# A change to a kernel

A Trainium2 kernel in Tile. Each change is traced through the code before it is run; then its result is given, and at the end why.

## The inputs

From the reference program:

~~~python
D_MODEL = 1024
BATCH = 1
SEQ = 512
DEPTH = 1
HEAD_DIM = 64
RWKV_HEADS = 4
RWKV_N = 64
RWKV_W = RWKV_HEADS * RWKV_N
RWKV_DECAY_RANK = 64
RWKV_AAA_RANK = 64
RWKV_GATE_RANK = 128
RWKV_LN_EPS = 64e-5
MLSTM_HEADS = 4
MLSTM_DV = 64
MLSTM_DK = 32
MLSTM_W = MLSTM_HEADS * MLSTM_DV
MLSTM_CONV = 4
MLSTM_CHUNK = 64
GATE_SOFTCAP = 15.0
SWA_Q_HEADS = 4
SWA_KV_HEADS = 2
SWA_WINDOW = 128
SWA_W = SWA_Q_HEADS * HEAD_DIM
SWA_KV_W = SWA_KV_HEADS * HEAD_DIM
FOX_HEADS = 4
FOX_W = FOX_HEADS * HEAD_DIM
ATTN_BLOCK = 128
REL_BUCKETS = 32
REL_MAX_DIST = 128
D_FF = 2816
FFN_CONV = 3
NORM_EPS = 1e-6
RWKV_SPLITS = (RWKV_W, RWKV_W, RWKV_W, RWKV_DECAY_RANK, RWKV_AAA_RANK, RWKV_GATE_RANK)
MLSTM_SPLITS = (2 * MLSTM_HEADS * MLSTM_DK, MLSTM_W, MLSTM_W, MLSTM_HEADS, MLSTM_HEADS)
SWA_SPLITS = (SWA_W, SWA_KV_W, SWA_KV_W)
FOX_SPLITS = (FOX_W, FOX_W, FOX_W, FOX_HEADS)
GROUP_SPLITS = (sum(RWKV_SPLITS), sum(MLSTM_SPLITS), sum(SWA_SPLITS), sum(FOX_SPLITS))
CHUNK = 64
def setup_inputs(seed=0):
    out = dict(first_inputs(seed))
    for name, value in second_inputs(seed + 1).items():
        if name != "x":
            out[name + "_2"] = value
    return out
def setup_inputs(seed=0):
    import zlib
    import numpy as np
    out = dict(_drawn_inputs(seed))
    spreads = {}
    factors = {'rwkv_w_up': 3.314,
     'rwkv_ln_b': 5.078,
     'mlstm_conv_b': 2.866,
     'mlstm_b_i': 8.0,
     'swa_sinks': 8.0,
     'ffn_conv_b': 4.006,
     'ffn1_norm_2': 8.0,
     'mix_norm_2': 3.45,
     'b_a_2': 61.751,
     'gla_out_norm_2': 64.0,
     'ffn2_norm_2': 31.92,
     'final_norm_2': 7.455}
    for name, (base, spread) in spreads.items():
        noise = np.random.default_rng([zlib.crc32(name.encode()), seed]).standard_normal(out[name].shape)
        drawn = base * np.exp(spread * noise) if base else spread * noise
        out[name] = jnp.asarray(drawn.astype(out[name].dtype))
    for name, factor in factors.items():
        out[name] = (out[name] * factor).astype(out[name].dtype)
    return out
~~~

## The kernel

This version passes the check below. Parts that the changes do not touch are left out, as marked.

~~~python
import math
from contextlib import ExitStack
import numpy as np
import concourse.bass as bass
import concourse.tile as tile
from concourse import mybir
F32 = mybir.dt.float32
F32R = mybir.dt.float32r
AF = mybir.ActivationFunctionType
ALU = mybir.AluOpType
AX = mybir.AxisListType
PSUM = bass.MemoryType.PSUM
P = 128
T = 512
DM = 1024
KD = DM // P
# ... lines 17 to 19 left out
ALL, LEFT, RIGHT = slice(0, T), slice(0, T // 2), slice(T // 2, T)
class Core:
# ... lines 22 to 28 left out
        self.wst = pool("wst", 3)
# ... lines 30 to 47 left out
    def pc(self, name, i=0, n=1):
        o = self.pcol[name] + i
        return self.par[:, o:o + n]
    def cc(self, name):
        o, n = self.ccol[name]
        return self.con[:, o:o + n]
    def bc(self, name):
        o, n = self.bcol[name]
        return self.byt[:, o:o + n]
    def chunk_sums(self, out, x):
        self.nc.vector.tensor_tensor_scan(out, self.bc("reset"), x, 0.0, op0=ALU.mult, op1=ALU.add)
    def psum(self, name="acc"):
        return self.acc.tile([P, T], F32, tag="acc", name=name)
    def split(self, hi, lo, src, eng="act"):
# ... lines 62 to 67 left out
    def stage(self, src):
        n = src.shape[1]
        st = self.wst.tile([P, 1024], F32, tag="st", name="st")[:, :n]
# ... lines 71 to 74 left out
    def weights(self, src, hold=None):
        nc = self.nc
        n = src.shape[1]
        st = self.stage(src)
        if hold is None:
            hi = self.whi.tile([P, 1024], F32R, tag="hi", name="hi")[:, :n]
            lo = self.wlo.tile([P, 1024], F32R, tag="lo", name="lo")[:, :n]
            self.split(hi, lo, st)
            return lambda i: (hi[:, i * P:(i + 1) * P], lo[:, i * P:(i + 1) * P])
        for q in range(0, n, 512):
            r = slice(0, min(512, n - q))
            self.split(hold[q // 512][:, r], hold[2 + q // 512][:, r], st[:, q:min(q + 512, n)])
        c = lambda i: slice(i % 4 * P, i % 4 * P + P)
        return lambda i: (hold[i // 4][:, c(i)], hold[2 + i // 4][:, c(i)])
    def mm3(self, ps, w, act, i, start, stop):
        for _ in self.mm3_steps(ps, w, act, i, start, stop):
            pass
    def mm3_steps(self, ps, w, act, i, start, stop):
        nc = self.nc
        (wh, wl), (ah, al) = w(i), act(i)
        nc.tensor.matmul(ps, wh, ah, start=start, stop=False)
        yield
        nc.tensor.matmul(ps, wl, ah, start=False, stop=False)
        yield
        nc.tensor.matmul(ps, wh, al, start=False, stop=stop)
        yield
    def mm(self, ps, w, act, order, start=True, stop=True):
        for n, i in enumerate(order):
            self.mm3(ps, w, act, i, start and n == 0, stop and n == len(order) - 1)
    def h_act(self, cols=slice(0, T)):
        return lambda i: (self.hh[:, i, cols], self.hl[:, i, cols])
    def newton(self, y, v):
        V = self.nc.vector
# ... lines 108 to 111 left out
        V.scalar_tensor_tensor(y, t, 1.5, y, op0=ALU.add, op1=ALU.mult)
# ... lines 113 to 115 left out
    def squares(self, part, src, first, cols=ALL, eng=None):
# ... lines 117 to 123 left out
    def rms(self, cols=ALL, psum=None, rc=None):
        nc, psum = self.nc, psum or self.psum
        j0, j1 = cols.start // P, cols.stop // P
        n = j1 - j0
        pc = psum("rms_pc")
# ... lines 129 to 143 left out
    def next_rms(self, psum=None):
        nc = self.nc
        self.new_sums()
        for m in range(KD):
            part = 0 if m in (0, 2, 4) else 1
            self.squares(part, self.x[:, m, :], m < 2, eng=None if part else nc.gpsimd)
        self.rc = self.tmp.tile([P, 4], F32, tag="rc", name="rc", bufs=1)
        pb = self.rms(psum=psum, rc=self.rc)
        self.r = self.tmp.tile([P, T], F32, tag="rms_r", name="rms_r", bufs=1)
        nc.scalar.copy(self.r, pb)
    def head_rsqrt(self, psum, sq, nh, mul, add, low=None, more=None, meanwhile=lambda: None):
# ... lines 155 to 157 left out
        pc = psum("hr_pc")
# ... lines 159 to 176 left out
        for i in range(n):
            pb = psum("hr_pb")
            for j in range(4):
                for a in range(nh):
                    o = (j * n + i) * nh + a
                    nc.tensor.matmul(pb[a * w:(a + 1) * w, j * P:(j + 1) * P],
                                     rc[:, o:o + 1].to_broadcast([P, w]),
                                     self.cc("ident"), start=True, stop=True)
            yield pb
    def prenorm_tile(self, gname, m, cols=ALL):
        nc = self.nc
        g = self.pc(gname, m)
        nc.scalar.activation(self.hh[:, m, cols], self.x[:, m, cols], AF.Copy, scale=g)
        nc.vector.scalar_tensor_tensor(self.hl[:, m, cols], self.x[:, m, cols], g,
                                       self.hh[:, m, cols].bitcast(F32),
                                       op0=ALU.mult, op1=ALU.subtract)
    def prenorm_half(self, gname):
        def between(cols):
            for m in range(KD):
                self.prenorm_tile(gname, m, cols)
        return between
    def project(self, w_ap, idx, psum=None):
        w = self.weights(w_ap[idx])
        ps = (psum or self.psum)("proj")
# ... lines 201 to 206 stand in the diff
            if n + 1 < len(jobs):
# ... lines 208 to 214 stand in the diff
        pool = lambda n, **k: ctx.enter_context(c.tc.tile_pool(name=name + n, bufs=1, **k))
        self.sp = pool("s")
        self.pp = ctx.enter_context(c.tc.tile_pool(name=name + "p", bufs=6, space=PSUM))
        self.turn = 0
    def psum(self, name="ps"):
        return self.pp.tile([P, T], F32, tag="ps", name=name)
    def slot(self, tag, dtype=F32):
        return self.sp.tile([P, T], dtype, tag=tag, name=tag)
    def small(self, tag, shape):
        return self.sp.tile(shape, F32, tag=tag, name=tag)
    def scratch(self, n=T):
        self.turn = (self.turn + 1) % 8
        return self.sp.tile([P, T + 2], F32, tag=f"t{self.turn}", name="t")[:, 0:n]
    def hold(self, tags):
        return [self.slot(t, F32R) for t in tags]
    def post(self, m, ps, cols, gname, last):
        c = self.c
        if m == 0 and cols.start == 0:
            self.yt = [None] * KD
            c.new_sums()
        c.squares(int(last), ps[:, cols], m == 0 or last, cols)
        if cols.start == 0:
            self.yt[m] = self.slot(f"{self.ytag}{m}")
        c.nc.scalar.activation(self.yt[m][:, cols], ps[:, cols], AF.Copy, scale=c.pc(gname, m))
    def residual(self, cols, gnext):
        c = self.c
        V = c.nc.vector
        r = c.rms(cols)
        for m in range(KD):
            t, x = self.yt[m][:, cols], c.x[:, m, cols]
            V.tensor_mul(t, t, r)
            V.tensor_add(x, x, t)
            c.prenorm_tile(gnext, m, cols)
    LEAD_HOLD = [[], [], [f"h{q}" for q in range(4)]]
    def lead_weights(self, w_up, idx, holds=LEAD_HOLD):
        return [self.c.weights(w_up[i], self.hold(h) if h else None) for i, h in zip(idx, holds)]
# ... lines 251 to 262 stand in the diff
    def out_proj(self, w_out, act, order, holds, emit, between, after, started={}):
        c = self.c
        ws = {}
        for m in range(KD):
            if m in started:
                emit(m, started[m], ALL)
            elif m < KD - len(holds):
                ps = self.psum()
                c.mm(ps, c.weights(w_out[m]), act(ALL), order)
                emit(m, ps, ALL)
            else:
                ws[m] = c.weights(w_out[m], self.hold(holds[m - KD + len(holds)]))
        res = after()
        pss = {m: self.psum() for m in ws}
        for cols in (LEFT, RIGHT):
            for m, w in ws.items():
                c.mm(pss[m][:, cols], w, act(cols), order)
                emit(m, pss[m], cols)
            between(cols)
        return res
    def up(self, w_up, gate, ready):
        c = self.c
        V = c.nc.vector
        self.fh, self.fl = [None] * MF, [None] * MF
# ... lines 287 to 301 left out
    def down_tile(self, w_down, m, ps, cols, ws=()):
# ... lines 303 to 317 left out
    def down(self, w_down, emit, between, after=lambda: None):
# ... lines 319 to 349 left out
        nc.scalar.activation(s, s, AF.Gelu_apprx_tanh, bias=c.pc("ffn_conv_b", m))
# ... lines 351 to 364 left out
class Rwkv:
    def __init__(self, c, ctx, w_in, dram):
        self.c, self.w_in, self.dram = c, w_in, dram
# ... lines 368 to 372 left out
        self.st = None
    def psum(self, name="ps"):
        return self.psm.tile([P, T], F32, tag="ps", name=name)
    def cpsum(self, name):
        return self.psc.tile([P, T], F32, tag="pc", name=name)
# ... lines 378 to 382 left out
    def prepare(self, ready, wa_up, g_up, load):
        c = self.c
        nc, V, A, PE = c.nc, c.nc.vector, c.nc.scalar, c.nc.tensor
        psum, full = self.psum, self.full
# ... lines 387 to 402 left out
        self.up = self.t1.tile([P, 256], F32, tag="up", name="up")
# ... lines 404 to 409 left out
        ar, sg, aa, kk, eb, sq = [], [], [], [], [], []
        for p in range(2):
            pw = psum("pw")
            PE.matmul(pw, self.up[0:64, p * P:(p + 1) * P], z[6][0:64, :], start=True, stop=True)
            ar.append(self.t1.tile([P, 2, T], F32, tag=f"ar{p}", name=f"ar{p}"))
            sg.append(ar[p][:, 0, :])
            A.activation(sg[p], pw, AF.Sigmoid, bias=c.pc("rwkv_w0", p))
            pa = psum("pa")
# ... lines 418 to 427 left out
        self.dec = self.t1.tile([P, 2, 8], F32, tag="dec", name="dec")
        yield
        cs = []
        for p in range(2):
# ... lines 432 to 438 left out
            A.activation(sg[p], sg[p], AF.Exp, scale=-K0)
            V.scalar_tensor_tensor(sg[p], kk[p], -1.0, sg[p], op0=ALU.mult, op1=ALU.mult)
            A.activation(cs[p], cs[p], AF.Exp, scale=K0)
# ... lines 442 to 445 left out
        self.ar, self.al, self.be, self.ka, self.rh, self.z = ar, sg, kk, aa, eb, z
        for p in range(2):
            A.activation(aa[p], aa[p], AF.Identity, scale=c.pc("rwkv_k_a", p),
                         bias=one_ka[:, p:p + 1])
            V.tensor_mul(aa[p], aa[p], z[2 + p])
            V.tensor_mul(eb[p], eb[p], z[p])
            nc.gpsimd.tensor_mul(z[p], z[p], aa[p])
            V.tensor_mul(aa[p], aa[p], cs[p])
        self.blocks = {}
        yield
        self.invert()
# ... lines 457 to 463 stand in the diff
        for p in range(2):
            brk = c.tmp.tile([P, T], F32, tag="rms_sq", name="brk")[:, 0:P]
            c.nc.scalar.activation(brk, c.cc("bones"), AF.Copy, scale=c.pc("rwkv_r_k", p))
            pb = self.psum("pb")
            c.nc.tensor.matmul(pb, brk, self.z[p], start=True, stop=True)
            c.nc.vector.tensor_mul(self.z[p], pb, self.z[4 + p])
    def invert(self):
        c = self.c
        nc, V, A, PE = c.nc, c.nc.vector, c.nc.scalar, c.nc.tensor
        self.lt = self.t1.tile([P, 4, 2, 2, P], F32, tag="lt", name="lt")
        for jj in range(2):
            pl = [self.psum("pl") for _ in range(2)]
            for a in range(2):
                for p in range(2):
                    for h in range(2):
                        r, j = slice(64 * h, 64 * h + 64), 2 * jj + a
                        tj = slice(j * P, (j + 1) * P)
                        PE.matmul(pl[h][:, (2 * a + p) * P:(2 * a + p + 1) * P], self.be[p][r, tj],
                                  self.al[p][r, tj], start=True, stop=True)
# ... lines 483 to 491 left out
        blk = self.work()[:, 0:256]
        nc.sync.dma_start(blk, down.rearrange("b (s e) -> (b s) e", s=16))
        blk = blk.rearrange("p (k i) -> p k i", k=16)
# ... lines 495 to 506 left out
    def local(self, j):
        c = self.c
        nc, V, A, PE = c.nc, c.nc.vector, c.nc.scalar, c.nc.tensor
        psum = self.psum
        tj = slice(j * P, (j + 1) * P)
# ... lines 512 to 514 left out
        for b in range(8):
            r = slice(16 * b, 16 * b + 16)
            nc.sync.dma_start(ttr[r, :, r], self.inv[b, j].rearrange("(s i k) -> i s k", s=8, i=16))
        tok, pm = [], self.pm[j % 2]
        for p in range(2):
            pt = psum("pt")
            for q, src in enumerate((self.al[p], self.be[p], self.ka[p], self.z[4 + p])):
                PE.transpose(pt[:, q * P:(q + 1) * P], src[:, tj], c.cc("ident"))
# ... lines 523 to 543 stand in the diff
            pairs = lambda t: t.rearrange("p (a b) -> p a b", b=n)
            first, second = slice(0, n // 2), slice(n // 2, n)
            for p in range(2):
                xs = self.xs[p]
                px = psum("px")
                for h in range(2):
                    PE.matmul(pairs(px[:, h * P:(h + 1) * P])[:, :, first], self.lt[:, j, h, p, :],
                              pairs(ttr[:, 4 * h + 2 * p, :])[:, :, first], start=True, stop=True)
                A.copy(pairs(xs)[:, :, first], pairs(px[:, 0:256])[:, :, first])
                py = psum("py")
                for h in range(2):
                    x, tt = xs[:, h * P:(h + 1) * P], ttr[:, 4 * h + 2 * p + 1, :]
                    if lev < 5:
                        PE.matmul(pairs(py[:, h * P:(h + 1) * P])[:, :, first], tt,
                                  pairs(x)[:, :, first], start=True, stop=True)
                    PE.matmul(pairs(py[:, (2 + h) * P:(3 + h) * P])[:, :, second], x,
                              pairs(tt)[:, :, second], start=True, stop=True)
                for w, r in ((0, first), (1, second)):
                    if lev == 5 and w == 0:
# ... lines 563 to 569 stand in the diff
        zw = []
        for p in range(2):
            pgv = psum("pgv")
            for h in range(2):
                PE.matmul(pgv[:, h * 64:(h + 1) * 64], pm[2 * p + h][:, 1, :],
                          tok[p][:, 3, h * 64:(h + 1) * 64], start=True, stop=True)
            gv = tile_([P, P], f"gv{p}", 1)
            A.copy(gv, pgv[:, 0:P])
# ... lines 578 to 584 left out
            zw.append(tile_([P, 2, P], f"zw{p}"))
            A.copy(zw[p], pz[:, 0:256].rearrange("p (a b) -> p a b", a=2))
        self.blocks[j] = tok, pm, zw
    def chain(self, j):
        c = self.c
        nc, V, A, PE = c.nc, c.nc.vector, c.nc.scalar, c.nc.tensor
        tok, pm, zw = self.blocks.pop(j)
        if self.st is None:
            self.st = self.t2.tile([P, 2, P], F32, tag="st", name="st", bufs=3)
            nc.gpsimd.memset(self.st, 0.0)
        us = [self.t2.tile([P, P], F32, tag=f"u{p}", name=f"u{p}", bufs=1) for p in range(2)]
        before = []
        for ch in range(2):
            r = slice(64 * ch, 64 * ch + 64)
            st = self.st
# ... lines 600 to 604 left out
            pst = self.cpsum("pst")
            sn = self.t2.tile([P, 2, P], F32, tag="st", name="st", bufs=3)
# ... lines 607 to 616 left out
        py = self.cpsum("py")
# ... lines 618 to 647 left out
        nc, V, A, PE = c.nc, c.nc.vector, c.nc.scalar, c.nc.tensor
# ... lines 649 to 663 left out
class Mixers:
    def __init__(self, c, ctx, w_in, spare):
        self.c, self.w_in = c, w_in
# ... lines 667 to 673 left out
    def psum(self, name="ps"):
        return self.psm.tile([P, T], F32, tag="ps", name=name)
    def tile(self, shape, tag, bufs=1):
        return self.mp.tile(shape, F32, tag=tag, name=tag, bufs=bufs)
    def scratch(self):
        return self.tile([P, T + 3], "g", 2)[:, 0:T]
    def values(self, n):
        c = self.c
        ps = c.project(self.w_in, n)
        t = self.scratch()
        c.nc.vector.tensor_mul(t, ps, c.r)
        pt = self.psum("pt")
        for j in range(4):
            c.nc.tensor.transpose(pt[:, j * P:(j + 1) * P], t[:, j * P:(j + 1) * P], c.cc("ident"))
        return pt.rearrange("p (a b) -> p a b", a=4)
    def gates(self):
        c = self.c
        V, A, PE = c.nc.vector, c.nc.scalar, c.nc.tensor
        ps = c.project(self.w_in, 19)
# ... lines 693 to 696 left out
        A.activation(th, u, AF.Tanh, scale=1.0 / 15.0)
# ... lines 698 to 700 left out
        A.activation(th, th, AF.Exp, scale=-1.0)
        A.activation(th, th, AF.Ln, bias=1.0)
        V.scalar_tensor_tensor(th, u, 0.0, th, op0=ALU.min, op1=ALU.subtract)
# ... lines 704 to 710 left out
        e, self.guard, self.top = th[0:R, :], self.tile([P, T], "A"), self.tile([P, T], "B")
# ... lines 712 to 716 left out
        A.activation(guard, guard, AF.Exp, scale=-1.0)
        pc = self.psum("pc")
# ... lines 719 to 725 left out
        nc, V, A = c.nc, c.nc.vector, c.nc.scalar
        self.qk = []
# ... lines 728 to 749 left out
    def mlstm_head(self, h):
        c = self.c
        V, A, PE = c.nc.vector, c.nc.scalar, c.nc.tensor
        off = [0, 512, 896, 1152, 1280]
        four = lambda t: t.rearrange("p (a b) -> p a b", a=4)
        hr, row = slice(32 * h, 32 * h + 32), slice(32 * h, 32 * h + 1)
        q, k = self.qk
        pm = self.psum("pm")
# ... lines 758 to 761 left out
        for i in range(4):
            bias = self.e[:, 4 * i + h:4 * i + h + 1]
            A.activation(ex[:, off[i]:off[i] + P], dg[:, i, :], AF.Exp, bias=bias, scale=-1.0)
            if i < 3:
                A.activation(ex[:, off[i] + P:off[i + 1]], pm[:, (i + 1) * P:T], AF.Exp,
                             bias=bias, scale=-1.0)
# ... lines 768 to 787 left out
        V, A = c.nc.vector, c.nc.scalar
# ... lines 789 to 810 left out
        ps = self.psum()
        nc.tensor.matmul(ps[0:4, 0:383], rl, ht, start=True, stop=True)
        row = self.tile([P, T], "A")[0:4, 0:383]
# ... lines 814 to 817 left out
    def window_inputs(self, scr):
        c = self.c
        V, A = c.nc.vector, c.nc.scalar
        self.bias = self.tile([P, 4, 256], "swb")
# ... lines 822 to 825 left out
        for n, f in ((12, 0.125), (13, 0.125), (14, 1.0)):
            ps = c.project(self.w_in, n)
            self.sq.append(self.tile([P, T], f"sw{n}"))
# ... lines 829 to 832 left out
    def window_block(self, j):
        c = self.c
        V, A, PE = c.nc.vector, c.nc.scalar, c.nc.tensor
        k0 = P if j == 0 else 0
        tj = slice(j * P, (j + 1) * P)
        sv = self.tile([P, 1280], "H")[:, 0:1024].rearrange("p (a b c) -> p a b c", a=2, b=2)
        for kv in range(2):
# ... lines 840 to 859 left out
            pt = self.psum("pt").rearrange("p (a b) -> p a b", a=2)
# ... lines 861 to 866 left out
            po = self.psum("po")
# ... lines 868 to 874 left out
        nc, V, A = c.nc, c.nc.vector, c.nc.scalar
# ... lines 876 to 898 left out
    def fox_block(self, p, j, out):
        c = self.c
        V, A, PE = c.nc.vector, c.nc.scalar, c.nc.tensor
        n = (j + 1) * P
        wt = []
        for g in range(2):
# ... lines 905 to 914 left out
            pt = self.psum("pt")
# ... lines 916 to 919 left out
        po = self.psum("po")
# ... lines 921 to 925 left out
    def steps(self, scr, rel, hot, out):
# ... lines 927 to 940 left out
        for p in range(2):
            yield from self.fox_inputs(p)
            out.append(self.tile([P, T], f"sw{12 + p}"))
# ... lines 944 to 948 left out
def mixer1(c, x_in, w_in, w_out, wa_up, g_up, consts, rel, hot, bytes_):
    nc, tc = c.nc, c.tc
    put = lambda i, t: c.split(c.hh[:, i, :], c.hl[:, i, :], t)
    with ExitStack() as ctx:
# ... lines 953 to 959 left out
        ws = []
# ... lines 961 to 965 left out
        ps = [c.psum() for _ in ws]
        for m in range(KD):
            c.prenorm_tile("norm_mix_pre", m)
            for i, w in enumerate(ws):
                c.mm3(ps[i], w, c.h_act(), m, m == 0, m == KD - 1)
        c.next_rms(mx.psum)
# ... lines 972 to 977 left out
        for m, hold in enumerate(holds):
            started[m] = c.weights(w_out[m], hold), c.psum()
            c.mm(started[m][1], started[m][0], c.h_act(), range(2, KD), stop=False)
        for p in range(2):
            put(p, rw.y[p])
        for m, (w, ps) in started.items():
            c.mm(ps, w, c.h_act(), range(2), start=False)
# ... lines 985 to 1018 stand in the diff
    yh, yl = ([None] * KD for _ in "hl")
    kept = {}
# ... lines 1021 to 1031 stand in the diff
        V.tensor_mul(u, u, c.r)
    def conv_b(m, ps):
        cu = sg.scratch(T + 2)
        nc.gpsimd.memset(cu[:, 0:2], 0.0)
        V.tensor_mul(cu[:, 2:T + 2], kept["u"], ps)
        kept["u"] = u = sg.slot(f"fh{m}")
        A.activation(u, cu[:, 0:T], AF.Copy, scale=c.pc("conv_w_2", m))
        for j in (1, 2):
            V.scalar_tensor_tensor(u, cu[:, j:T + j], c.pc("conv_w_2", 4 * j + m), u,
                                   op0=ALU.mult, op1=ALU.add)
        V.tensor_mul(u, u, c.r)
    def conv_c(m, ps):
        u = sg.scratch()
        V.tensor_mul(u, kept["u"], ps)
        yh[4 + m], yl[4 + m] = (slot(f"{t}{4 + m}", F32R) for t in ("fh", "fl"))
        c.split(yh[4 + m], yl[4 + m], u)
# ... lines 1048 to 1057 stand in the diff
    work = c.background(w_in, jobs)
# ... lines 1059 to 1078 stand in the diff
        V.tensor_mul(near[p][0], q[p], k[p])
        b2, q2 = pairs(b[p], 2), pairs(q[p], 2)
        e = sg.scratch()[:, 0:T // 2]
        V.tensor_sub(e, b2[:, :, 1], b2[:, :, 0])
# ... lines 1083 to 1089 stand in the diff
            for j in range(4):
                PE.matmul(pn[:, 16 * w:16 * w + 16].rearrange("p (g s) -> p g s", g=2)[:, :, 2 * j + p],
                          near[p][w][:, j * P:(j + 1) * P], c.cc("hsel"), start=True, stop=True)
                fill(1)
    for g in range(2):
        for jj in range(2):
            o = 8 * g + 4 * jj
            V.tensor_mul(sc[g][jj], c.cc("ident").unsqueeze(1).to_broadcast([P, 4, P]),
# ... lines 1098 to 1134 stand in the diff
        A.activation(e, b[p], AF.Exp, scale=1.0 / 16)
        V.tensor_mul(q[p], q[p], e)
        kd.append(four(slot(f"fl{18 + p}")))
        pt = psum("pt")
# ... lines 1139 to 1178 stand in the diff
        A.activation(sq[h], o[h], AF.Square)
    for h, rs in enumerate(c.head_rsqrt(psum, sq, 1, 1.0 / P, EPS, meanwhile=lambda: fill(24))):
        V.scalar_tensor_tensor(o[h], o[h], c.pc("gla_out_norm_2"), rs, op0=ALU.mult, op1=ALU.mult)
    for _ in work:
        pass
    for h in range(4):
        yh[h], yl[h] = (slot(f"{t}{h}", F32R) for t in ("fh", "fl"))
        V.tensor_mul(o[h], o[h], qk[h])
# ... lines 1187 to 1189 left out
    return sg.out_proj(w_out, lambda cols: lambda i: (yh[i][:, cols], yl[i][:, cols]),
                       [4, 5, 6, 7, 0, 1, 2, 3],
                       [[f"fh{8 + q}" for q in range(4)], [f"fl{8 + q}" for q in range(4)],
                        [f"fl{12 + q}" for q in range(4)]],
# ... lines 1194 to 1214 left out
def build_consts():
    def table():
        cols, parts = {}, []
        def add(name, a):
            b = np.zeros((P, a.shape[1]), a.dtype)
            b[:a.shape[0]] = a
            cols[name] = (sum(q.shape[1] for q in parts), a.shape[1])
            parts.append(b)
        return cols, parts, add
    i = np.arange(P)
    blk = lambda b: (i[:, None] // b) == (i[None, :] // b)
    lower = i[:, None] > i[None, :]
    f32 = lambda a: np.asarray(a, dtype=np.float32)
    fcol, fparts, add = table()
    add("ident", f32(np.eye(P)))
    add("ones", f32(np.ones((P, P))))
    add("bones", f32(blk(64)))
    add("above", f32(np.where(lower.T, -1e30, 0.0)))
    add("below", f32(np.where(lower, 1e30, 0.0)))
    add("hsel", f32((i[:, None] // 64) == np.arange(2)[None, :]))
    add("rows", f32(i[:, None] == 32 * np.arange(4)[None, :]))
    add("is_cap", f32((i % 32 > 0)[:, None]))
    add("not_cap", f32((i % 32 == 0)[:, None]))
    add("eps", np.full((P, 1), EPS, np.float32))
    gs = np.zeros((P, 4), np.float32)
    gs[32 * np.arange(4), np.arange(4)] = 64 * EPS
    add("eps_rows", gs)
# ... lines 1242 to 1252 stand in the diff
    big = 16 + (np.log(np.maximum(dc, 1).astype(np.float32) / 16) / math.log(8.0) * 16).astype(np.int32)
    bucket = np.where(dc < 16, dc, np.minimum(big, 31))
    hot = np.zeros((33, 383), np.float32)
    hot[bucket[ok], np.arange(383)[ok]] = 1.0
    hot[32, ~ok] = -1e30
    return (fcol, np.concatenate(fparts, 1)), (bcol, np.concatenate(bparts, 1)), hot
def pack_params(vecs):
    cols, parts, o = {}, [], 0
    for name, v in vecs:
        v = np.asarray(v).reshape(-1)
        n = -(-v.size // P)
        b = np.zeros((n * P,), np.float32)
        b[:v.size] = v
        cols[name] = o
        parts.append(b.reshape(n, P).T)
        o += n
    return cols, np.ascontiguousarray(np.concatenate(parts, 1))
def build_program(tc, x_in, w_in, w_out, w_up, w_down, f1_up, f1_down, w_in2, w_out2, f2_up, f2_down,
                  wa_up, g_up, wa2, rel, params, consts, bytes_, hot, out, cols):
    nc = tc.nc
    with ExitStack() as ctx:
        c = Core(tc, ctx, params, consts, bytes_, *cols)
        started = mixer1(c, x_in, w_in, w_out, wa_up, g_up, consts, rel, hot, bytes_)
        sg = Segment(c, ctx, "d")
        first = [0, MF, 1, MF + 1, 2]
        slots = lambda *a: [[f"f{t}{i + q}" for q in range(4)] for t, i in a]
        sg.ytag = "fh"
        ws = sg.out_proj(w_out, c.h_act, [2, 3, 4, 5, 6, 7, 0, 1], slots(("l", 0), ("l", 4), ("l", 8)),
# ... lines 1281 to 1284 left out
        sg.up(w_up, conv_gate(c, sg), sg.lead(w_up, first, ws, []))
        sg.ytag = "t"
        ws = sg.down(w_down, lambda m, ps, cols: sg.post(m, ps, cols, "norm_ffn_post",
                                                   (m, cols) in ((7, LEFT), (6, RIGHT))),
                     lambda cols: sg.residual(cols, "ffn1_norm_2"),
                     lambda: sg.lead_weights(f1_up, first[:3]))
# ... lines 1291 to 1297 stand in the diff
def columns1():
    m, w, f = 1024, 1800, 2312
    span = lambda a, n: list(range(a, a + n))
    cols = span(0, 1024) + span(m, 256) + span(m + 512, 256)
    for h in (0, 2, 1, 3):
# ... lines 1303 to 1311 left out
def take_cols(w, cols):
    r = np.zeros((w.shape[0], len(cols)), w.dtype)
    c = np.array(cols)
# ... lines 1315 to 1344 left out
    arrays, cols = pack({n: np.asarray(v) for n, v in inputs.items()})
# ... lines 1346 to 1355 left out
~~~

## The check

Each version is built for the chip and then run in the instruction-level simulator with its race detector on. The run must end, and the outputs must be finite and agree with the reference within bounds. A version can fail by a data race, a semaphore race, a deadlock, NaN or inf, wrong values, a read of memory that it has not written, or a refusal by the build. The simulator fills memory that was never written with NaN and refuses most reads of bytes that still belong to an earlier tile. Tile gives a tile its slot at its first write; tiles of one tag take their slots in the order in which the code first writes them, while other ready work may be reordered; a deadlock over slots is found when the kernel is built. The race detector takes semaphore waits and drains, with what follows from them, as order. Queue order serves between TensorE's matmuls and transposes, except in the row-tile case below; on another engine it does not order a compute instruction's write after an earlier compute instruction's read, whatever the distance. It also counts as data races, when nothing orders them, two engines on one PSUM bank and 32-partition quadrant, reads included; two matmuls from different row tiles of one tiling mode into one bank and quadrant; and two Pool instructions in which different Q7 cores both read or both write the same 16 partitions, the cores being counted from each operand's start partition. A wait on an engine's compute instruction covers its earlier compute instructions. Most reads of SBUF or PSUM bytes last written under another tensor's name are refused, padding included.

## Change 1, to the kernel above

~~~diff
--- before.py
+++ after.py
@@ -201,6 +201,7 @@
         self.mm(ps, w, self.h_act(), range(KD))
         return ps
     def background(self, w_ap, jobs):
+        later = None
         w = self.weights(w_ap[jobs[0][0]])
         for n, (idx, done) in enumerate(jobs):
             ps, now = self.psum("proj"), w
@@ -208,7 +209,11 @@
                 w = self.weights(w_ap[jobs[n + 1][0]])
             for i in range(KD):
                 yield from self.mm3_steps(ps, now, self.h_act(), i, i == 0, i == KD - 1)
-            done(ps)
+                if later and i == 3:
+                    later()
+            later = done(ps)
+        if later:
+            later()
 class Segment:
     def __init__(self, c, ctx, name):
         self.c = c
@@ -251,12 +256,15 @@
     def lead(self, w_up, idx, ws, more):
         c = self.c
         tiles = [(w, self.psum()) for w in ws]
-        for cols in (LEFT, RIGHT):
-            for k in range(KD):
-                for w, ps in tiles:
-                    c.mm3(ps[:, cols], w, c.h_act(cols), k, k == 0, k == KD - 1)
-                if cols == RIGHT and k == 3:
-                    c.next_rms()
+        go = lambda cols, k, t: c.mm3(t[1][:, cols], t[0], c.h_act(cols), k, k == 0, k == KD - 1)
+        for cols, n in ((LEFT, KD), (RIGHT, 4)):
+            for k in range(n):
+                for t in tiles:
+                    go(cols, k, t)
+        c.next_rms()
+        for t in tiles:
+            for k in range(4, KD):
+                go(RIGHT, k, t)
         res = {i: ps for i, (w, ps) in zip(idx, tiles)}
         res.update((i, c.project(w_up, i, self.psum)) for i in more)
         return res
@@ -457,7 +465,7 @@
         self.pm = [[self.work()[:, 0:384].rearrange("p (a b) -> p a b", a=3) for _ in range(4)]
                    for _ in range(2)]
         self.xs = [self.t1.tile([P, 256], F32, tag=f"xs{p}", name=f"xs{p}") for p in range(2)]
-        for t in self.pm[0] + self.pm[1] + self.xs:
+        for t in self.xs:
             nc.gpsimd.memset(t, 0.0)
     def bonus(self):
         c = self.c
@@ -523,21 +531,14 @@
             tok.append(tile_([P, 4, P], f"tok{p}"))
             A.copy(tok[p], pt.rearrange("p (a b) -> p a b", a=4))
             ps = [psum("pm") for _ in range(2)]
-            for ch in range(2):
-                o, tc = slice(64 * ch, 64 * ch + 64), slice(j * P + 64 * ch, j * P + 64 * ch + 64)
-                for h in range(2):
-                    r = slice(64 * h, 64 * h + 64)
-                    PE.matmul(ps[h][o, 0:64], self.be[p][r, tc], self.rh[p][r, tc],
-                              start=True, stop=True)
-                for h in range(2):
-                    r = slice(64 * h, 64 * h + 64)
-                    PE.matmul(ps[h][o, 64:192].rearrange("p (a b) -> p a b", a=2),
-                              self.ka[p][r, tc], self.ar[p][r, :, tc], start=True, stop=True)
+            for h in range(2):
+                r = slice(64 * h, 64 * h + 64)
+                PE.matmul(ps[h][:, 0:P], self.be[p][r, tj], self.rh[p][r, tj], start=True, stop=True)
+                PE.matmul(ps[h][:, P:3 * P].rearrange("p (a b) -> p a b", a=2),
+                          self.ka[p][r, tj], self.ar[p][r, :, tj], start=True, stop=True)
             three = lambda t: t.rearrange("p (a b) -> p a b", a=3)
             for h in range(2):
-                for ch in range(2):
-                    o = slice(64 * ch, 64 * ch + 64)
-                    V.tensor_mul(pm[2 * p + h][o, :, o], three(ps[h][o, 0:192]), three(c.bc("mask3")[o, :]))
+                V.tensor_mul(pm[2 * p + h], three(ps[h][:, 0:3 * P]), three(c.bc("mask3")))
         for lev in (4, 5):
             yield
             n = 2 << lev
@@ -563,7 +564,7 @@
                         continue
                     V.copy_predicated(
                         ttr[:, 2 * p + w:8:4, :].rearrange("p s (a b) -> p s a b", b=n)[:, :, :, r],
-                        pairs(c.bc(f"lev{lev}")[:, w * P:(w + 1) * P])[:, :, r].unsqueeze(1)
+                        pairs(c.bc(f"{('low', 'lev')[w]}{lev}"))[:, :, r].unsqueeze(1)
                         .to_broadcast([P, 2, P // n, n // 2]),
                         py[:, 256 * w:256 * w + 256].rearrange("p (s a b) -> p s a b", s=2, b=n)[:, :, :, r])
         yield
@@ -985,34 +986,42 @@
             started[m] = ps
         nc.gpsimd.dma_start(c.x, x_in)
     return started
-FILL = (2, 2, 2)
+FILL = (2, 1, 2, 5, 60)
 def mixer2(c, sg, w_in, ready, w_out, wa2_in, after):
     nc = c.nc
     V, A, PE = nc.vector, nc.scalar, nc.tensor
     psum, slot = sg.psum, sg.slot
     four = lambda t: t.rearrange("p (a b) -> p a b", a=4)
-    proj = lambda i, own=False: ready[i] if i in ready else c.project(w_in, i, psum if own else None)
+    w23 = [c.weights(w_in[i]) for i in (2, 3)]
+    ready[2] = psum()
+    c.mm(ready[2], w23[0], c.h_act(), range(KD))
     wa2 = slot("h2")[0:16, 0:256]
     nc.gpsimd.dma_start(wa2, wa2_in)
+    reset = slot("h0")
+    nc.gpsimd.memset(reset, 1.0)
+    nc.gpsimd.memset(four(reset)[:, :, 0:1], 0.0)
     al = sg.scratch()[0:16, :]
-    V.tensor_mul(al, proj(4, True)[0:16, :], c.r[0:16, :])
-    b = []
+    V.tensor_mul(al, ready[4][0:16, :], c.r[0:16, :])
+    b, tm = ([None] * 2 for _ in range(2))
+    ta = c.wst.tile([P, 1024], F32, tag="st", name="ta").rearrange("p (a b) -> p a b", a=2)
     for p in range(2):
         pa = psum("pa")
         PE.matmul(pa, wa2[:, p * P:(p + 1) * P], al, start=True, stop=True)
-        t = sg.scratch()
-        A.activation(t, pa, AF.Abs, bias=c.pc("b_a_2", p))
-        A.activation(t, t, AF.Exp, scale=-1.0)
-        A.activation(t, t, AF.Ln, bias=1.0)
-        m = sg.scratch()
-        V.tensor_scalar(m, pa, c.pc("b_a_2", p), 0.0, op0=ALU.add, op1=ALU.min)
-        V.tensor_sub(t, m, t)
-        b.append(slot(f"fh{8 + p}"))
-        c.chunk_sums(b[p], t)
+        tm[p] = sg.scratch()
+        A.activation(ta[:, p, :], pa, AF.Abs, bias=c.pc("b_a_2", p))
+        V.tensor_scalar(tm[p], pa, c.pc("b_a_2", p), 0.0, op0=ALU.add, op1=ALU.min)
+    A.activation(ta, ta, AF.Exp, scale=-1.0)
+    A.activation(ta, ta, AF.Ln, bias=1.0)
+    for p in range(2):
+        V.tensor_sub(tm[p], tm[p], ta[:, p, :])
+        b[p] = slot(f"fh{8 + p}")
+        V.tensor_tensor_scan(b[p], reset, tm[p], 0.0, op0=ALU.mult, op1=ALU.add)
     qk = []
+    ready[3] = psum()
+    c.mm(ready[3], w23[1], c.h_act(), range(KD))
     for n in range(4):
         qk.append(slot(f"fh{10 + n}"))
-        V.scalar_tensor_tensor(qk[n], proj(n, True), 0.125 if n < 2 else 1.0, c.r,
+        V.scalar_tensor_tensor(qk[n], ready[n], 0.125 if n < 2 else 1.0, c.r,
                                op0=ALU.mult, op1=ALU.mult)
     q, k = qk[:2], qk[2:]
     vt = [slot(f"fh{14 + j}") for j in range(4)]
@@ -1021,11 +1030,13 @@
     def value(h, ps):
         t = sg.scratch()
         V.tensor_mul(t, ps, c.r)
-        pt = psum("pt")
-        for j in range(4):
-            PE.transpose(pt[:, j * P:(j + 1) * P], t[:, j * P:(j + 1) * P], c.cc("ident"))
-        for j in range(4):
-            A.copy(vt[j][:, h * P:(h + 1) * P], pt[:, j * P:(j + 1) * P])
+        def later():
+            pt = psum("pt")
+            for j in range(4):
+                PE.transpose(pt[:, j * P:(j + 1) * P], t[:, j * P:(j + 1) * P], c.cc("ident"))
+            for j in range(4):
+                A.copy(vt[j][:, h * P:(h + 1) * P], pt[:, j * P:(j + 1) * P])
+        return later
     def conv_u(m, ps):
         kept["u"] = u = sg.slot(f"fl{m}")
         V.tensor_mul(u, ps, c.r)
@@ -1048,10 +1059,8 @@
     def out_gate(h, ps):
         V.tensor_mul(qk[h], ps, c.r)
         A.activation(qk[h], qk[h], AF.Silu)
-    for h in range(2):
-        value(h, proj(5 + h))
     bind = lambda f, m: lambda ps: f(m, ps)
-    jobs = [(5 + h, bind(value, h)) for h in (2, 3)]
+    jobs = [(5 + h, bind(value, h)) for h in range(4)]
     for m in range(4):
         jobs += [(i + m, bind(f, m)) for i, f in ((13, conv_u), (21, conv_b), (17, conv_c))]
     jobs += [(9 + h, bind(out_gate, h)) for h in range(4)]
@@ -1059,20 +1068,30 @@
     def fill(n):
         for _ in range(n):
             next(work, None)
+    fill(FILL[4])
     sc = [[four(slot(f"fl{8 + 2 * g + jj}")) for jj in range(2)] for g in range(2)]
     pairs = lambda t, n: t.rearrange("p (a b) -> p a b", b=n)
+    mq = [[slot(f"fh{18 + 2 * i + p}").rearrange("p (j g t) -> p j g t", j=4, g=2)
+           for p in range(2)] for i in range(2)]
+    for t in mq[1] + mq[0]:
+        nc.gpsimd.memset(t, 0.0)
+    mk = [[slot(f"fl{12 + 2 * i + p}") for p in range(2)] for i in range(2)]
     def level(lev):
-        n, ql = 2 << lev, []
+        n, kl, ql = 2 << lev, mk[lev % 2], mq[lev % 2]
         for p in range(2):
             e = sg.scratch()
             V.tensor_sub(pairs(e, n), pairs(b[p], n),
                          pairs(b[p], n)[:, :, n // 2 - 1].unsqueeze(2).to_broadcast([P, T // n, n]))
             A.activation(e, e, AF.Abs)
             A.activation(e, e, AF.Exp, scale=-1.0 / 16)
-            ql.append(slot(f"fl{12 + 2 * p + lev % 2}"))
-            for src, r in ((k[p], slice(0, n // 2)), (q[p], slice(n // 2, n))):
-                V.tensor_mul(pairs(ql[p], n)[:, :, r], pairs(src, n)[:, :, r], pairs(e, n)[:, :, r])
-        return ql
+            r = slice(0, n if lev < 3 else n // 2)
+            V.tensor_mul(pairs(kl[p], n)[:, :, r], pairs(k[p], n)[:, :, r], pairs(e, n)[:, :, r])
+            for g in range(2):
+                r = slice(64 * g, 64 * g + 64)
+                second = lambda t: t[r, :].rearrange("p (j a b) -> p j a b", j=4, b=n)[:, :, :, n // 2:n]
+                V.tensor_mul(ql[p][r, :, g, :].rearrange("p j (a b) -> p j a b", b=n // 2),
+                             second(q[p]), second(e))
+        return kl, ql
     near = []
     for p in range(2):
         near.append([sg.scratch() for _ in range(2)])
@@ -1083,7 +1102,7 @@
         A.activation(e, e, AF.Exp, scale=1.0 / 16)
         V.tensor_mul(e, e, q2[:, :, 1])
         V.tensor_mul(pairs(near[p][1], 2), pairs(k[p], 2), e.unsqueeze(2).to_broadcast([P, T // 2, 2]))
-    ql = level(1)
+    nxt = level(1)
     pn = psum("pn")
     for w in range(2):
         for p in range(2):
@@ -1098,37 +1117,36 @@
                          pn[:, o:o + 4].unsqueeze(2).to_broadcast([P, 4, P]))
             V.copy_predicated(
                 sc[g][jj].rearrange("p s (a b) -> p s a b", b=2)[:, :, :, 1],
-                pairs(c.bc("lev0")[:, P:2 * P], 2)[:, :, 1].unsqueeze(1).to_broadcast([P, 4, P // 2]),
+                pairs(c.bc("lev0"), 2)[:, :, 1].unsqueeze(1).to_broadcast([P, 4, P // 2]),
                 pn[:, 16 + o:16 + o + 4].unsqueeze(2).to_broadcast([P, 4, P // 2]))
-    for lev in range(1, 6):
-        n, now = 2 << lev, ql
-        if lev < 5:
-            ql = level(lev + 1)
+    for lev in range(1, 7):
+        n, (kl, ql) = 2 << lev, nxt
+        if lev < 6:
+            nxt = level(lev + 1)
         for jj in range(2):
-            pss = [psum("ps") for g in range(2)]
+            ps = psum("ps")
             for p in range(2):
                 for i in range(2):
-                    for g in range(2):
-                        r = slice(64 * g, 64 * g + 64)
-                        tj = slice((2 * jj + i) * P, (2 * jj + i + 1) * P)
-                        o = (2 * i + p) * 64
-                        PE.matmul(pairs(pss[g][:, o:o + 64], n // 2), now[p][r, tj],
-                                  pairs(now[p][r, tj], n)[:, :, n // 2:n], start=True, stop=True)
-                    fill(4)
+                    j, o = 2 * jj + i, (2 * i + p) * P
+                    PE.matmul(ps[:, o:o + P], kl[p][:, j * P:(j + 1) * P],
+                              ql[p][:, j, :, :].rearrange("p g t -> p (g t)"), start=True, stop=True)
+                    fill(FILL[3])
             for g in range(2):
-                V.copy_predicated(
-                    sc[g][jj].rearrange("p s (a b) -> p s a b", b=n)[:, :, :, n // 2:n],
-                    pairs(c.bc(f"lev{lev}")[:, P:2 * P], n)[:, :, n // 2:n].unsqueeze(1)
-                    .to_broadcast([P, 4, P // n, n // 2]),
-                    pss[g][:, 0:256].rearrange("p (s a b) -> p s a b", s=4, b=n // 2))
-    dec = sg.small("dec", [P, 2, 8])
+                src = ps.rearrange("p (s g t) -> p s g t", s=4, g=2)[:, :, g, :]
+                if lev == 6:
+                    A.copy(sc[g][jj][0:64, :, 64:P], src[0:64, :, :])
+                else:
+                    V.copy_predicated(
+                        sc[g][jj].rearrange("p s (a b) -> p s a b", b=n)[:, :, :, n // 2:n],
+                        pairs(c.bc(f"lev{lev}"), n)[:, :, n // 2:n].unsqueeze(1)
+                        .to_broadcast([P, 4, P // n, n // 2]),
+                        src.rearrange("p s (a b) -> p s a b", b=n // 2))
+    dec = sg.small("dec", [P, 2, 4])
     kd = []
     for p in range(2):
-        b3 = b[p].rearrange("p (a b) -> p a b", b=64)
-        A.activation(dec[:, p, :], b3[:, :, 63], AF.Exp, scale=1.0 / 16)
+        A.activation(dec[:, p, :], four(b[p])[:, :, P - 1], AF.Exp, scale=1.0 / 16)
         e = sg.scratch()
-        V.tensor_sub(e.rearrange("p (a b) -> p a b", b=64),
-                     b3[:, :, 63].unsqueeze(2).to_broadcast([P, 8, 64]), b3)
+        V.tensor_sub(four(e), four(b[p])[:, :, P - 1].unsqueeze(2).to_broadcast([P, 4, P]), four(b[p]))
         A.activation(e, e, AF.Exp, scale=1.0 / 16)
         V.tensor_mul(k[p], k[p], e)
         e = sg.scratch()
@@ -1139,40 +1157,39 @@
         for j in range(4):
             PE.transpose(pt[:, j * P:(j + 1) * P], k[p][:, j * P:(j + 1) * P], c.cc("ident"))
         A.copy(kd[p], four(pt))
-    st = four(slot("fl16"))
-    nc.gpsimd.memset(st, 0.0)
+    st = None
     o = [slot(f"fh{18 + h}") for h in range(4)]
     for j in range(4):
+        tj = slice(j * P, (j + 1) * P)
         po = psum("po")
         for h in range(4):
             PE.matmul(po[:, h * P:(h + 1) * P], vt[j][:, h * P:(h + 1) * P],
-                      sc[h % 2][j // 2][:, 2 * (j % 2) + h // 2, :], start=h == 0, stop=False)
+                      sc[h % 2][j // 2][:, 2 * (j % 2) + h // 2, :], start=h == 0,
+                      stop=j == 0 and h == 3)
             fill(FILL[0])
-        for ch in range(2):
-            r = slice(64 * ch, 64 * ch + 64)
-            for h in range(4):
-                PE.matmul(po[:, h * P + 64 * ch:h * P + 64 * ch + 64], st[:, h, :],
-                          q[h // 2][:, j * P + 64 * ch:j * P + 64 * ch + 64],
-                          start=False, stop=ch == 1 and h == 3)
-                fill(FILL[1])
+        if j < 3:
             pst = psum("pst")
             for p in range(2):
-                PE.matmul(pst[:, p * 256:(p + 1) * 256], kd[p][r, j, :],
-                          vt[j][r, p * 256:(p + 1) * 256], start=True, stop=True)
+                PE.matmul(pst[:, p * 256:(p + 1) * 256], kd[p][:, j, :],
+                          vt[j][:, p * 256:(p + 1) * 256], start=True, stop=True)
                 fill(FILL[2])
-            sn = four(slot("fl17" if ch == 0 else "fl16"))
-            up = sg.scratch()
+        if j > 0:
+            for h in range(4):
+                PE.matmul(po[:, h * P:(h + 1) * P], st[:, h, :], q[h // 2][:, tj],
+                          start=False, stop=h == 3)
+                fill(FILL[1])
+        if j < 3:
+            sn = four(slot(f"fl{16 + j % 2}"))
             for p in range(2):
-                V.tensor_mul(up[:, p * 256:(p + 1) * 256].rearrange("p (a b) -> p a b", a=2),
-                             pst[:, p * 256:(p + 1) * 256].rearrange("p (a b) -> p a b", a=2),
+                up = sn[:, 2 * p:2 * p + 2, :] if st is None else sg.scratch()[:, 0:256].rearrange("p (a b) -> p a b", a=2)
+                V.tensor_mul(up, pst[:, p * 256:(p + 1) * 256].rearrange("p (a b) -> p a b", a=2),
                              c.cc("hsel").unsqueeze(2).to_broadcast([P, 2, P]))
-                V.scalar_tensor_tensor(sn[:, 2 * p:2 * p + 2, :].rearrange("p a b -> p (a b)"),
-                                       st[:, 2 * p:2 * p + 2, :].rearrange("p a b -> p (a b)"),
-                                       dec[:, p, 2 * j + ch:2 * j + ch + 1],
-                                       up[:, p * 256:(p + 1) * 256], op0=ALU.mult, op1=ALU.add)
+                if st is not None:
+                    V.scalar_tensor_tensor(sn[:, 2 * p:2 * p + 2, :], st[:, 2 * p:2 * p + 2, :],
+                                           dec[:, p, j:j + 1], up, op0=ALU.mult, op1=ALU.add)
             st = sn
         for h in range(4):
-            A.copy(o[h][:, j * P:(j + 1) * P], po[:, h * P:(h + 1) * P])
+            A.copy(o[h][:, tj], po[:, h * P:(h + 1) * P])
     sq = []
     for h in range(4):
         sq.append(sg.scratch())
@@ -1242,11 +1259,12 @@
     bcol, bparts, add = table()
     add("reset", f32(np.repeat((np.arange(T) % 64 > 0)[None, :], P, 0)))
     add("strict", f32(blk(64) & lower.T))
-    c, q = i[:, None] % 64, np.arange(64)[None, :]
-    add("mask3", f32(np.concatenate([q >= c, q > c, q >= c], 1)))
+    add("mask3", f32(np.concatenate([blk(64) & ~lower, blk(64) & lower.T, blk(64) & ~lower], 1)))
     for n in range(6):
         m = blk(2 << n) & ~blk(1 << n) & lower
-        add(f"lev{n}", f32(np.concatenate([m, m.T], 1)))
+        add(f"lev{n}", f32(m.T))
+    for n in (4, 5):
+        add(f"low{n}", f32(blk(2 << n) & ~blk(1 << n) & lower))
     d = 255 - np.arange(383)
     ok = (d >= 0) & (d < 128)
     dc = np.clip(d, 0, 127)
@@ -1291,7 +1309,7 @@
         sg.up(f1_up, silu_gate(c, sg), sg.lead(f1_up, first, ws, first[3:]))
         ws = sg.down(f1_down, add_half(c), c.prenorm_half("mix_norm_2"),
                      lambda: sg.lead_weights(w_in2, [4, 0, 1]))
-        ws = mixer2(c, sg, w_in2, sg.lead(w_in2, [4, 0, 1], ws, [2, 3]), w_out2, wa2,
+        ws = mixer2(c, sg, w_in2, sg.lead(w_in2, [4, 0, 1], ws, []), w_out2, wa2,
                     lambda: sg.lead_weights(f2_up, first, slots(("h", 12), ("h", 16), ("l", 16)) + [["fh20", "fh21", "fl20", "fl21"], [f"h{q}" for q in range(4)]]))
         sg.up(f2_up, silu_gate(c, sg), sg.lead(f2_up, first, ws, []))
         sg.down(f2_down, add_half(c), final_norm(c, sg, out))
~~~

### Trace

1. Hunks in order.
 - `background`: a job's `done` may return a `later`, run after step i == 3 of the next job.
 - `lead`: the RIGHT half, k 4..7, now runs tile by tile after `next_rms`.
 - `invert`/`prepare`: the memsets of the eight `pm` tiles go.
 - `local`: whole-width `pm` matmuls, [128, 384] of one bank per h, one masked multiply each; the level mask is now `low4` or `lev{n}`.
 - `mixer2` head: `w23`, `ready[2]`, `ready[3]`, `reset` in slot h0, `ta` in tag st, and a scan over 128.
 - `value` is split, and four value jobs go to the background.
 - `level`: buffers `mk` (fl12..15) and `mq` (fh18..21).
 - Score loop: levels 1..6, one bank per jj.
 - State loop: one step per 128 tokens, `dec` [P, 2, 4], states in fl16/fl17.
 - Tables: `mask3` 384 wide, `lev` 128 wide, new `low4`/`low5`. Call site: `more` is `[]`.

2. RWKV `pm`. Does any byte of `pm` stay unwritten? `PE.matmul(ps[h][:, 0:P], ...)` writes columns 0..127 and `ps[h][:, P:3 * P]` writes 128..383, M = 128. `V.tensor_mul(pm[2 * p + h], ...)` then writes all 3x128. So the memset is not needed. h = 0 uses rows 0..63 and h = 1 rows 64..127 of the array, two row tiles, but into `ps[0]` and `ps[1]`, two separate PSUM tiles. The collision of row tiles on one bank, which the Trainium skill's PSUM page describes, does not arise.

3. Does the mask give the old values? Rows are s and columns t: `blk(64) & ~lower` is t >= s in one chunk, and `lower.T` is t > s. These equal the old `q >= c`, `q > c`, `q >= c` on the diagonal blocks, and zero elsewhere. Cross-chunk products are multiplied by 0; could they be inf? The decay sums restart every 64 tokens, so the exponents stay bounded within a chunk, at roughly 0.6 x 64 = 39 if K0 is the usual constant. That is finite; K0 itself is in an omitted line.

4. `pm` slots now get their first write in `local`, `pm[1]` only at j = 1. `work()` is in omitted lines. The tiles already had to survive all of `local`, so nothing printed takes their tags in between.

5. Level masks. `('low', 'lev')[w]`: at lev 4, w = 0 reads `low4` (the old m) and w = 1 reads `lev4` (m.T). At lev 5, w = 0 is skipped. `lev0` was `[:, P:2 * P]`, the m.T half, and is now the whole entry. All printed readers agree. Byte columns: 512 + 128 + 384 + 768 + 256 = 2048, against 512 + 128 + 192 + 1536 = 2368 before; smaller.

6. `lead`. LEFT k 0..7, RIGHT k 0..3 for all tiles, then `next_rms`, then RIGHT k 4..7 per tile. For one tile, start is at k == 0 and stop at k == 7, and RIGHT's start comes after LEFT is complete. Clearing the bank's bits then costs nothing.

7. `mixer2` head, PSUM. Six slots: ready 4, 0, 1, 2, then pa, pa; that is six. `ready[3]` is the seventh and takes the slot of `ready[4]`, whose only reader is the `al` multiply, earlier in the code. No cycle. `w23` holds two unheld weight pairs; `lead_weights(w_in2, [4, 0, 1])` already holds two together (4 and 0), so the depth suffices. `ta` is the third use of tag st (depth 3) after the two stages, and is wholly written by the two Abs calls before Exp reads it.

8. `reset`: h0 last held weights of index 1, read in `lead`; the memset waits for that. It is all 1, with 0 at columns 0, 128, 256, 384. Both memsets start at partition 0, so each Q7 core covers the same partitions, and Tile orders the overlap. The scan gives `b` per 128 tokens.

9. Scratch rotation, eight tags. `fill(60)`: each job is 24 steps, so `done` of job 0 runs at call 25, `later` 0 at 37, `done` 1 at 49, `later` 1 at 61. After the fill, t1 is still unread. Name t0's tag a and t1's a+1. The near tiles and their e take a+2..a+7; `level(1)` takes a and a+1. So the p = 1 `e` needs t1's slot, while t1's transposes come at call 61, inside the pn loop, later in the code. Is that a deadlock? The transposes need t1 (written), `ident` and a PSUM slot for pt. On TensorE the first pn matmul precedes them and needs `near[0][0]`, which VectorE writes before `level(1)`. `pn` and `pt` need slots whose readers are earlier VectorE work. Nothing in that chain needs the blocked `e`, so the cycle does not close.

10. Next wrap: `done` 2 at call 73 is the 13th pn fill, after w = 1, p = 1, j = 0. Its scratch is tag a+2, `near[0][0]`, last read in pn calls 1..4. Then `level(2)` takes a+3 and a+4: `near[0][1]` was read in calls 9..12, and a+4 was an e. Closed.

11. `level`, first and last trips. lev 1, n = 4: `kl` whole in fl14/15; lev 2: whole in fl12/13. lev 3..6 rewrite only first halves, leaving finite older values whose result rows the predicate drops. lev 6 copies only rows 0..63. So no unwritten byte reaches TensorE. `mq`: the memset covers all 512 columns; head g writes rows 64g.. in column group g only, so the opposite group stays zero and K = 128 sums one head. Both inputs of that multiply start at partition 64g, the same quadrant.

12. Score matmul: o = (2i + p) x 128, ending at 512, one bank. Each matmul starts its own columns and accumulates nothing. `src` is "s g t" with t = 64 and P//n groups of n/2: 4 x 32 x 2 at lev 1. Index s = 2i + p matches `2 * (j % 2) + h // 2`. lev 6 puts s in 0..63, t in 64..127, formerly zero from the `ident` product. This is right for a 128-token chunk.

13. State. j = 0: sn in fl16 is the masked product, both p halves written. j = 1: po adds S0·q, sn in fl17 = S0·dec[1] + up. j = 2: fl16 again, after S0's readers at j = 1. j = 3 reads S2 and makes no new state. `dec`, `kd` and exp(b/16) all use column 127 of each 128 block, so the decay is consistent. The exponents are non-positive, so there is no overflow. po: start at h == 0, stop at h == 3 for j = 0, else at the state's h == 3.

14. `o` reuses fh18..21: its first writes come after all `mq` reads. `out_gate` overwrites qk at call 409 at the earliest; fills reach 60 + 16 + 240 + 32 + 12 + 12 = 372 before the state loop ends. So q and k are read first.

15. Forecast. No fault followed from the printed lines. The riskiest access is the `level(1)` scratch over t1; it closes because the transposes at call 61 need nothing behind it. What remains is the omitted `work` and table readers. A pass is expected.

Verdict before the run: it passes the check (chance of passing: 82 in 100).

### Result

The version passed the check.

## Why change 1 passed

A near version read memory that it had not written, or went out of bounds:

~~~text
RuntimeError: Attempt to read data for sbuf tensor fl13_9344 (id: 1173) accessed memory that's potentially conflicting with
  - fl13_9168 (line 222, 
~~~

From that version to this one (the hunks that bear on the fault; 13 others are left out):

~~~diff
--- before.py
+++ after.py
@@ -1069,6 +1076,7 @@
     for t in mq[1] + mq[0]:
         nc.gpsimd.memset(t, 0.0)
+    mk = [[slot(f"fl{12 + 2 * i + p}") for p in range(2)] for i in range(2)]
     def level(lev):
-        n, kl, ql = 2 << lev, [], mq[lev % 2]
+        n, kl, ql = 2 << lev, mk[lev % 2], mq[lev % 2]
         for p in range(2):
             e = sg.scratch()
@@ -1077,5 +1085,4 @@
             A.activation(e, e, AF.Abs)
             A.activation(e, e, AF.Exp, scale=-1.0 / 16)
-            kl.append(slot(f"fl{12 + 2 * p + lev % 2}"))
             r = slice(0, n if lev < 3 else n // 2)
             V.tensor_mul(pairs(kl[p], n)[:, :, r], pairs(k[p], n)[:, :, r], pairs(e, n)[:, :, r])
~~~

The change could most easily have broken in `level`. From level 3 on, `r = slice(0, n if lev < 3 else n // 2)` writes only half of each `kl` tile, while the matmul takes all of it as `kl[p][:, j * P:(j + 1) * P]`. `mk` is now made once. Levels 1 and 2 write fl14/fl15 and fl12/fl13 whole, so later levels leave finite older values under the same tensor's name. The stale halves yield only result rows that the `lev{n}` predicate drops; level 6 copies only rows 0..63.

The near version called `kl.append(slot(f"fl{12 + 2 * p + lev % 2}"))` at every level. Tag fl13 then belongs to p = 0 at levels 1, 3 and 5, each a new tile. The message refuses a read of `fl13_9344` that conflicts with `fl13_9168`. It does not name the levels: likely level 3's half-written tile over level 1's bytes.

The deciding rule is the check's, borne out by the message: most reads of bytes last written under another tensor's name are refused, as the matmul's read of `kl` was. The kernel before the change also made a tile per level, but `ql` was filled whole, first half from `k`, second from `q`, so nothing stale was read.

On a chip. No chip run of this version is shown, and a pass in the simulator leaves that open.

The trace in hindsight. Step 11 decided it: levels 1 and 2 write `kl` whole, and "lev 3..6 rewrite only first halves, leaving finite older values" that are dropped. Step 15 instead named the `level(1)` scratch as riskiest. Step 13 is false in "`dec`, `kd` and exp(b/16) all use column 127": `A.activation(e, b[p], AF.Exp, scale=1.0 / 16)` takes every column of `b`; only `dec` and the difference for `kd` use column 127. In step 3, "0.6 x 64 = 39" is 38.4, and K0 there is a guess from an omitted line; step 4 rests on the omitted `work`. The fill counts 25, 37, 49, 61, 73, 372 and 409 recount correctly. The pass settles the scratch and PSUM slot doubts of steps 7, 9 and 10 for the build.

To carry over. When a loop writes only part of a tile that a matmul reads whole, check whether the tile is made once and fully written earlier, or made anew on each trip, where the rest still belongs to an older tile.
